# A change to a kernel

A Trainium2 kernel in raw Bass. Each change is traced through the code before it is run; then its result is given, and at the end why.

## The inputs

From the reference program:

~~~python
D_MODEL = 1024
BATCH = 1
SEQ = 256
DEPTH = 1
DEC_BATCH = 8
DEC_SEQ = 4
PAST_LEN = 2048
PAGE_SIZE = 128
D_PLE = 256
MIX_A = D_MODEL // 2
MIX_B = D_MODEL - MIX_A
H_A = 4
DV_A = MIX_A // H_A
DK_A = DV_A // 2
H_B = 4
DV_B = MIX_B // H_B
DK_B = DV_B
N_EXPERTS = 32
TOP_K = 4
D_FF = D_MODEL
SWIGLU_LIMIT = 7.0
SWIGLU_ALPHA = 1.702
CHUNK = 64
EXPERT_BLOCK = 128
LN_EPS = 1e-5
NORM_EPS = 1e-6
LB_FLOOR = 1e-20
DEEPNORM_ALPHA = (2 * DEPTH) ** 0.25
DEEPNORM_BETA = (8 * DEPTH) ** -0.25
SPLIT_SIZES = (H_A * DK_A, H_A * DK_A, MIX_A, MIX_A, H_A, H_A, H_B * DK_B, H_B * DK_B, MIX_B, MIX_B)
N_IN = sum(SPLIT_SIZES)
SPLIT_POINTS = tuple(int(s) for s in np.cumsum(SPLIT_SIZES)[:-1])
kernel_name = 'mlstm_hgrn2_moe_deepnorm_step'
~~~

The reference program's inputs, by name, type and shape:

~~~text
x_prompt: float32 [1, 256, 1024]
x_sample: float32 [8, 4, 1024]
state_mlstm_C: float32 [1, 8, 4, 64, 128]
state_mlstm_n: float32 [1, 8, 4, 64]
state_mlstm_m: float32 [1, 8, 4]
state_hgrn_S: float32 [1, 8, 4, 128, 128]
p_prompt: float32 [1, 1, 256, 256]
p_sample: float32 [1, 8, 4, 256]
ln_in_g: float32 [1024]
ln_in_b: float32 [1024]
w_in: float32 [1, 1024, 3592]
mlstm_ig_bias: float32 [1, 4]
mlstm_fg_bias: float32 [1, 4]
mlstm_norm_g: float32 [1, 512]
hgrn_lb_logits: float32 [1, 512]
hgrn_norm_g: float32 [1, 512]
w_out: float32 [1, 1024, 1024]
ln1_g: float32 [1, 1024]
ln1_b: float32 [1, 1024]
w_router: float32 [1, 1024, 32]
b_router: float32 [1, 32]
w_gate: float32 [1, 32, 1024, 1024]
b_gate: float32 [1, 32, 1024]
w_up: float32 [1, 32, 1024, 1024]
b_up: float32 [1, 32, 1024]
w_down: float32 [1, 32, 1024, 1024]
b_down: float32 [1, 32, 1024]
w_ple_gate: float32 [1, 1024, 1024]
w_ple_proj: float32 [1, 256, 1024]
ln2_g: float32 [1, 1024]
ln2_b: float32 [1, 1024]
~~~

## The kernel

This version passes the check below. Parts that the changes do not touch are left out, as marked.

~~~python
from contextlib import ExitStack
import numpy as np
import concourse.bass as bass
from concourse import mybir
F32 = mybir.dt.float32
BF16 = mybir.dt.bfloat16
I32 = mybir.dt.int32
U32 = mybir.dt.uint32
U8 = mybir.dt.uint8
ALU = mybir.AluOpType
ACT = mybir.ActivationFunctionType
AX_X = mybir.AxisListType.X
P = 128
D = 1024
# ... lines 15 to 20 stand in the diff
DKA, DV = 64, 128
NE, TOPK = 32, 4
DPLE = 256
BLK = 64
NPAIR = NE // 2
NXP = (NT * TOPK - 1) // BLK // 2 + 1
# ... lines 27 to 29 left out
ALPHA = 2.0 ** 0.25
LN_EPS, NORM_EPS, LB_FLOOR = 1e-5, 1e-6, 1e-20
STATE_PAIR0, N_STATES = 1, 6
# ... lines 33 to 39 stand in the diff
LEVELS = [1, 2, 4, 8, 16, 32, 64]
# ... lines 41 to 49 left out
NWIDE = len(PLACES)
# ... lines 51 to 57 stand in the diff
    f = np.zeros((P, CF_W), np.float32)
# ... lines 59 to 62 left out
        f[h, CF_HEAD + h * P:CF_HEAD + (h + 1) * P] = 1.0
# ... lines 64 to 69 stand in the diff
        m[:, 1 + n] = (p // (2 * half) == t // (2 * half)) & (p % (2 * half) < half) & (t % (2 * half) >= half)
# ... lines 71 to 79 left out
def trunk_step(nc, a, o):
    w_in = a["w_in"][0].rearrange("(kt p) n -> p kt n", p=P)
    w_out = a["w_out"][0].rearrange("(kt p) n -> kt p n", p=P)
    w_pg = a["w_ple_gate"][0].rearrange("(p kt) n -> kt p n", p=P)
# ... lines 84 to 89 stand in the diff
    with ExitStack() as ctx:
        place = {}
        free = [-(-nc.sbuf_base // 32) * 32]
        def sb(name, shape, dt=F32):
            size = {F32: 4, I32: 4, U32: 4, BF16: 2, U8: 1}[dt]
            for n in shape[1:]:
                size *= n
            place[name] = (free[0], free[0] + size)
            free[0] += -(-size // 32) * 32
            return nc.alloc_sbuf_tensor_at(name, shape, dt, offset=place[name][0])
        def over(name, shape, first, skip, until, dt=F32):
            at, size = place[first][0] + skip, {F32: 4, BF16: 2}[dt]
            for n in shape[1:]:
                size *= n
            assert at + size <= place[until][1], (name, at + size - place[until][1])
            return nc.alloc_sbuf_tensor_at(name, shape, dt, offset=at)
# ... lines 106 to 109 left out
        S = Semaphores()
# ... lines 111 to 117 stand in the diff
        masks = sb("masks", [P, (2 + len(LEVELS)) * P], U8)
        eps = sb("eps", [P, 4])
        lns = sb("lns", [P, 3, 2, 6])
        mv = sb("mv", [P, 3, 4])
        w_if = sb("w_if", [P, KT, 2 * H])
        w_r = sb("w_r", [P, KT, NE])
        br = sb("br", [P, NE])
        G = sb("G", [P, H, NT])
# ... lines 126 to 128 left out
        T = [sb("T0", [P, H, NT])]
        EM = sb("EM", [P, H, NT])
# ... lines 131 to 137 left out
        rows = sb("rows", [H, 6, NT])
# ... lines 139 to 152 left out
        logit = sb("logit", [P, NE])
        top_v = sb("top_v", [P, 3, 8])
        top_i = sb("top_i", [P, 3, 8], U32)
        top_f = sb("top_f", [P, 3, 8])
        neg_v = sb("neg_v", [P, 3])
        gsum = sb("gsum", [P, 3])
        gate = sb("gate", [P, 3, TOPK])
        oneh = sb("oneh", [P, 3, TOPK, NE])
        pick = sb("pick", [P, 3, NE])
        ex = sb("ex", [P, 4, NE])
        row_of = sb("row_of", [P, 3, NE + 1])
# ... lines 164 to 170 left out
        xb_s = sb("xb_s", [3 * NS, D], BF16)
        n_old = nc.alloc_sbuf_tensor_at("n_old", [P, H * DKA], F32, offset=place["xb_s"][0])[3 * NS:3 * NS + NSEQ, :]
        ident_b, ident_s = sb("ident_b", [P, P], BF16), sb("ident_s", [3 * NS, NS], BF16)
# ... lines 174 to 188 left out
        sp_s, cp_s, np_s = view(T[3], 0, 512), view(T[3], 512, 256), view(T[3], 768, H * DKA)[0:1, :]
        p_in = view(V, 0, 3 * DPLE).rearrange("p (i d) -> p i d", i=3)
# ... lines 191 to 201 stand in the diff
        y_s = over("y_s", [P, D], "G", 32768, "EM")
        GT = [over(f"GT{n}", [P, NT], "AB", 1152 * n, "AB") for n in range(3)]
        OH = over("OH", [P, 3, 4 * BLK], "AA", 3072, "AA", BF16)
        GW = over("GW", [P, 3, 2 * BLK], "AA", 0, "AA")
        xT2 = over("xT2", [P, KT, NT], "T1", 0, "T2")
        ple = over("ple", [P, 3, D], "S0", 8 * D, "C0")
        ple_w = [over("ple_w0", [P, D], "C0", 4 * D, "C0"), over("ple_w1", [P, D], "T3", 0, "T3")]
        ps = ctx.enter_context(nc.psum_tensor("ps", [P, 8, 512], F32))
# ... lines 210 to 215 left out
        def wide_full(t):
            place_n = PLACES[t % NWIDE]
            before = len(range(2 * place_n, PRE, RING)) if place_n < 6 else 0
# ... lines 219 to 224 stand in the diff
        iota = cf[:, CF_IOTA:CF_IOTA + NE]
        seq_of = cf[0:NS, CF_SEQ:CF_SEQ + NSEQ]
# ... lines 227 to 230 left out
        def scores(buf, part=P):
# ... lines 232 to 234 left out
        def value(i, n, rows=P):
# ... lines 236 to 241 left out
        def columns(i, half, bank):
            if i < 2:
                return [(ps[:, bank, :], slice(half * 512, (half + 1) * 512))]
            return [(ps[NS * q:NS * q + NS, bank, 0:256], slice(q * 256, (q + 1) * 256)) for q in (2 * half, 2 * half + 1)]
        def out_bank(i, half):
            return 2 * i + half if i < 2 else 4
# ... lines 248 to 250 left out
        rows_iota = cf[:, CF_IOTA:CF_IOTA + BLK]
        N_VB = 2 * H
        block = ctx.enter_context(nc.Block())
        @block.sync
# ... lines 255 to 261 stand in the diff
                    sp.dma_start(cf[:, :], a["const_f"]).then_inc(S["const_in"], 16)
            def wide_free(t, j=None):
                if t < NWIDE:
                    place_n = PLACES[t]
                    if place_n == 6:
                        return sp.wait_ge(S["x_norm"], 6)
# ... lines 268 to 277 left out
            def ring_load(src, split):
# ... lines 279 to 281 left out
                dst = ring[:, s, :].rearrange("p (k n) -> p k n", k=2) if split else ring[:, s, :]
# ... lines 283 to 300 left out
            extra = sp.value_load(n_exti[0:1, 0:1], min_val=0, max_val=NXP)
            with sp.If(extra > 0):
                with sp.Fori(0, NXP) as j:
                    with sp.If(extra > j):
                        e = [sp.value_load(blk_ei[0:1, bass.ds(j * 2 + (NE + q), 1)], min_val=0, max_val=NE - 1)
                             for q in range(2)]
# ... lines 307 to 316 stand in the diff
                pool.dma_start(gains[:, 1, :], a["hgrn_norm_g"][0].rearrange("(h d) -> d h", d=P)).then_inc(S["vec_in"], 16)
# ... lines 318 to 321 left out
                pool.wait_ge(S["ln_var"], 1)
                for n, name in enumerate(("b_gate", "b_up", "b_down")):
                    pool.dma_start(view(T[n], 0, D)[0:NE, :], a[name][0]).then_inc(S["bias_in"], 16)
                pool.dma_start(flat(T[3]), a["const_m"]).then_inc(S["mask_in"], 16)
                for i, (_, r) in enumerate(TILES):
                    pool.dma_start(p_in[0:r, i, :], p_src[i]).then_inc(S["p_in"], 16)
# ... lines 328 to 333 stand in the diff
                    g, hh = h // 2, h % 2
                    pool.dma_start(C0[64 * hh:64 * hh + 64, :, g, :],
# ... lines 336 to 342 stand in the diff
# ... lines 343 to 360 left out
            nc.gpsimd.tensor_tensor(C0[:, :, :, :], C0[:, :, :, :],
# ... lines 362 to 373 stand in the diff
# ... lines 374 to 393 left out
            with nc.allow_non_contiguous_dma(reason="small states laid out by partition"):
# ... lines 395 to 397 left out
                pool.dma_start(o[4][0].rearrange("b h -> h b"), rows[:, 3, NP - 1:NP]).then_inc(S["st_out"], 16)
                pool.dma_start(o[8][0].rearrange("b h -> h b"), rows[:, 3, NP + TS - 1:NT:TS]).then_inc(S["st_out"], 16)
                pool.dma_start(o[9][0].rearrange("b h d v -> d (b h) v"),
                               S0[:, :, :, :].rearrange("p b h v -> p (b h) v")).then_inc(S["st_out"], 16)
# ... lines 402 to 412 stand in the diff
            def slot_ready(n):
# ... lines 414 to 432 stand in the diff
                if c >= 27:
                    pe.wait_ge(S["gb_ok"], c - 26)
                elif c >= 2:
# ... lines 436 to 656 left out
            def prompt_states_a():
                for h in range(H):
                    g, lo = h // 2, 64 * (h % 2)
                    for i in range(2):
                        last = mm(ps[lo:lo + 64, 6, g * DV:(g + 1) * DV], KAt[:, i, h * DKA:(h + 1) * DKA],
                                  value(i, h)[:, 0:DV], start=i == 0, stop=i == 1)
                state_done(last)
                for i in range(2):
                    mm(ps[0:1, 3, 0:H * DKA], ones[:, 0:1], KAt[:, i, :], start=i == 0, stop=i == 1)
                last = mm(ps[3 * NS:3 * NS + NSEQ, 3, H * DKA:2 * H * DKA], seq_of, KAt[0:NS, 2, :], start=True, stop=True)
                state_done(last)
# ... lines 668 to 681 left out
            def route(i):
                t0, r = TILES[i]
                pe.wait_ge(S["xT_ok"], 8 + 2 * i)
# ... lines 685 to 723 stand in the diff
                if u == 0:
# ... lines 725 to 727 left out
                    pe.wait_ge(S["cb_added"], 5 * (PLE_PAIR0 + n if n < KT else PLE_LAST))
# ... lines 729 to 825 left out
            def later_rows(p, n):
                g = p // 2 + 1
                pe.wait_ge(S["OH_ok"], g + 1)
                if n < 2:
                    pe.wait_ge(S["cb_added"], 5 * p)
# ... lines 831 to 834 left out
# ... lines 835 to 840 stand in the diff
# ... lines 841 to 847 left out
                if p < GATHERS and k == KT - 1:
                    for n in range(1, 4):
# ... lines 850 to 860 stand in the diff
# ... lines 861 to 887 left out
            extra = pe.value_load(n_exti[0:1, 0:1], min_val=0, max_val=NXP)
            with pe.If(extra > 0):
                with pe.Fori(0, NXP) as j:
                    with pe.If(extra > j):
# ... lines 892 to 904 left out
                        pe.wait_ge(S["hTe_ok"], j * 2 + (2 * NPAIR + 2))
                        products(p, 2 * KT, 4, lambda k, q: hTe[:, k, 64 * q:64 * q + 64], 2, sel[0], nothing, S["y_mm"])
                        pe.wait_ge(S["GT_ok"], j + (NPAIR + 1))
                        pe.wait_ge(S["y_ok"], j + (NPAIR + 1))
                        for n in range(5):
# ... lines 910 to 915 stand in the diff
            def f(out, in_, func, **kw):
# ... lines 917 to 930 stand in the diff
                norm_scale(i, i + 1)
                if i:
                    copy_xT(i - 1, 0, 6)
# ... lines 934 to 947 left out
            for c, (buf, j) in enumerate(dest):
# ... lines 949 to 1013 left out
                if c == 25:
                    act.wait_ge(S["ssB_ok"], 9)
# ... lines 1016 to 1034 stand in the diff
            f(T[0][:, :, NP:NT], T[0][:, :, NP:NT], ACT.Exp).then_inc(S["kd_exp"], 1)
# ... lines 1036 to 1047 left out
            def gates(i):
                r = TILES[i][1]
                act.wait_ge(S["top_ok"], i + 1)
                f(gate[0:r, i, :], top_v[0:r, i, 0:TOPK], ACT.Exp, bias=neg_v[0:r, i:i + 1],
                  accum_out=gsum[0:r, i:i + 1]).then_inc(S["gate_exp"], 1)
            copy_xT(0, 6, 0)
            norm_scale(1, 5)
# ... lines 1055 to 1066 stand in the diff
                gates(i)
            def copy_rows(n, dst, src):
                act.wait_ge(S["rows_mm"], n + 1)
                f(dst, src.rearrange("p (k s) -> p k s", k=dst.shape[1]), ACT.Copy).then_inc(S["xTe_ok"], 1)
# ... lines 1071 to 1081 left out
            def copy_y(p):
                act.wait_ge(S["y_mm"], p * 4 + 4)
                f(y_s[:, :], ps[:, 4:6, :].rearrange("p b n -> p (b n)"), ACT.Copy).then_inc(S["y_ok"], 1)
            for n in range(2):
                copy_rows(n, xTe[0][:, 4 * n:4 * n + 4, 0:128], ps[:, n, :])
            for p in range(NPAIR):
                if p >= 1:
                    copy_y(p - 1)
# ... lines 1090 to 1096 stand in the diff
                swish(p)
# ... lines 1098 to 1112 left out
            extra = act.value_load(n_exti[0:1, 0:1], min_val=0, max_val=NXP)
# ... lines 1114 to 1129 left out
        def _(dve):
            step = Steps(dve, S["dve_steps"])
            tt, ts, stt = nc.vector.tensor_tensor, nc.vector.tensor_scalar, nc.vector.scalar_tensor_tensor
# ... lines 1133 to 1170 stand in the diff
            step(nc.vector.memset(oneh[:, :, :, :], 0.0))
            step(nc.vector.memset(AB[:, :, :, :], 0.0))
            step(nc.vector.memset(ABs[:, :, :], 0.0))
# ... lines 1174 to 1180 stand in the diff
            step(nc.vector.memset(gate[:, :, :], 0.0))
            step(nc.vector.memset(row_of[:, :, :], -1.0))
# ... lines 1183 to 1186 left out
            for n in range(3):
                b, part = view(T[n], 0, D)[0:NE, :], view(T[3], 0, D)[0:NE, :]
# ... lines 1189 to 1405 left out
            gs = G[:, :, NP:NT].rearrange("p h (b t) -> p h b t", b=NSEQ)
            tt(T[0][:, :, NP:NT].rearrange("p h (b t) -> p h b t", b=NSEQ),
               gs[:, :, :, TS - 1:TS].to_broadcast([P, H, NSEQ, TS]), gs, ALU.subtract).then_inc(S["kd_sub"], 1)
# ... lines 1409 to 1420 stand in the diff
            dve.wait_ge(S["kat_mm"], 1)
            norm(0, 4)
            for i, (_, r) in enumerate(TILES):
                src = ps[0:r, 5 + i // 2, (i % 2) * 256:(i % 2) * 256 + 256]
                tt(KAt[0:r, i, :].rearrange("p (h d) -> p h d", h=H), src.rearrange("p (h d) -> p h d", h=H),
                   cols[0:r, i, 1, :].unsqueeze(2).to_broadcast([r, H, DKA]), ALU.mult).then_inc(S["kat_ok"], 1)
            mixer_residual(1)
            dve.wait_ge(S["kbt_mm"], 1)
# ... lines 1429 to 1455 stand in the diff
                   row_of[:, :, 4 * g:4 * g + 4].unsqueeze(3).to_broadcast([P, 3, 4, BLK]), ALU.is_equal).then_inc(S["OH_ok"], 1)
            def gate_matrix(p):
                c0 = 2 * BLK * (p % 2)
                dve.wait_ge(S["OH_ok"], p // 2 + 1)
                tt(GW[:, :, :].rearrange("p i (e s) -> p i e s", e=2),
                   OH[:, :, c0:c0 + 2 * BLK].rearrange("p i (e s) -> p i e s", e=2),
                   gate_of[:, :, 2 * p:2 * p + 2].unsqueeze(3).to_broadcast([P, 3, 2, BLK]), ALU.mult).then_inc(S["GW_ok"], 1)
            def selector(p, buf):
# ... lines 1464 to 1478 stand in the diff
                dve.wait_ge(S["sg_ok"], p + 1)
                tt(g_s[:, :], g_s[:, :], h_s[:, :], ALU.mult).then_inc(S["gs_ok"], 1)
            def up_half(p):
                dve.wait_ge(S["gs_ok"], p + 1)
                for half in range(2):
                    dve.wait_ge(S["up_mm"], p * 4 + (2 * half + 2))
                    c = slice(half * 512, (half + 1) * 512)
                    ts(h_s[:, c], ps[:, 2 + half, :], LIMIT, -LIMIT, ALU.min, ALU.max).then_inc(S["u_ok"], 1)
                    dve.wait_ge(S["u_ok"], p * 2 + (half + 1))
                    stt(by_row(y_s[:, :])[:, 64 * half:64 * half + 64, :], h_s[:, c].rearrange("r (p k) -> r p k", k=KT), 1.0,
# ... lines 1489 to 1515 stand in the diff
                step(ts(gate[0:r, i, :], gate[0:r, i, :], gsum[0:r, i:i + 1], None, ALU.mult))
# ... lines 1517 to 1531 left out
            step(ts(ext[:, 0, 0:NXP], iota[:, 0:NXP], 2.0, None, ALU.mult))
            step(tt(ext[:, 1, 0:NXP], ext[:, 0, 0:NXP], ex[:, 1, NE - 1:NE].to_broadcast([P, NXP]), ALU.is_lt))
# ... lines 1534 to 1540 stand in the diff
# ... lines 1541 to 1564 left out
                if 1 <= p and p + 1 < NPAIR:
                    dve.wait_ge(S["y_mm"], 4 * p)
# ... lines 1567 to 1573 stand in the diff
                    with dve.If(extra > j):
                        dve.wait_ge(S["cb_added"], j * 5 + 5 * NPAIR)
# ... lines 1576 to 1589 left out
                        dve.wait_ge(S["GW_ok"], j + (NPAIR + 1))
                        dve.sem_inc(S["OH_ok"], 1)
                        tt(sel[0][:, :, :], cf[0:3 * NE, CF_PMOD:CF_PMOD + BLK].unsqueeze(1).to_broadcast([3 * NE, 2, BLK]),
                           blk_e[0:3 * NE, bass.ds(j * 2 + NE, 2)].unsqueeze(2).to_broadcast([3 * NE, 2, BLK]),
                           ALU.is_equal).then_inc(S["sel_ok"], 1)
# ... lines 1595 to 1602 stand in the diff
                norm_apply(i, 7 + i)
# ... lines 1604 to 1626 left out
~~~

## The check

Each version is built for the chip and then run in the instruction-level simulator with its race detector on. The run must end, and the outputs must be finite and agree with the reference within bounds. A version can fail by a data race, a semaphore race, a deadlock, NaN or inf, wrong values, a read of memory that it has not written, or a refusal by the build. The simulator fills memory that was never written with NaN and refuses most reads of bytes that still belong to an earlier tile. The race detector takes semaphore waits and drains, with what follows from them, as order. Queue order serves between TensorE's matmuls and transposes, except in the row-tile case below; on another engine it does not order a compute instruction's write after an earlier compute instruction's read, whatever the distance. It also counts as data races, when nothing orders them, two engines on one PSUM bank and 32-partition quadrant, reads included; two matmuls from different row tiles of one tiling mode into one bank and quadrant; and two Pool instructions in which different Q7 cores both read or both write the same 16 partitions, the cores being counted from each operand's start partition. A wait on an engine's compute instruction covers its earlier compute instructions. Most reads of SBUF or PSUM bytes last written under another tensor's name are refused, padding included.

## Change 1, to the kernel above

~~~diff
--- before.py
+++ after.py
@@ -15,6 +15,7 @@
 KT = D // P
 NP, NSEQ, TS = 256, 8, 4
 NS = NSEQ * TS
+QW = D // 4
 NT = NP + NS
 TILES = [(0, P), (P, P), (NP, NS)]
 H = 4
@@ -33,7 +34,9 @@
 PER_PAIR = 2
 PLE_PAIR0, PLE_LAST = 5, 14
 UNITS = [(0, (0,)), (0, (1,)), (1, (0,)), (1, (1,)), (2, (0, 1))]
-ROUTE_BANKS = (7, 2, 4)
+ROUTE_BANKS = (7, 2, 0)
+ROW_BANKS = (7, 2)
+RANK_BANK, STAT_BANK = 4, 3
 CB_BANKS = (6, 7, 6, 7, 6)
 GATHERS = NPAIR - 2
 LIMIT, SWIGLU_ALPHA = 7.0, 1.702
@@ -51,7 +54,8 @@
 PER = 3 * KT
 USED_PER = PER - 6
 CF_IDENT, CF_ONES, CF_TRI, CF_HEAD, CF_PMOD, CF_IOTA, CF_SEQ = 0, 128, 256, 384, 896, 1024, 1088
-CF_W = 1096
+CF_SAME, CF_TRI4, CF_QUARTER = 1096, 1224, 1352
+CF_W = 1356
 def constant_arrays():
     p = np.arange(P)[:, None]
     t = np.arange(P)[None, :]
@@ -64,6 +68,9 @@
     f[:, CF_PMOD:CF_PMOD + BLK] = p % NE
     f[:, CF_IOTA:CF_IOTA + BLK] = np.arange(BLK)
     f[:, CF_SEQ:CF_SEQ + NSEQ] = (p // TS) == np.arange(NSEQ)
+    f[:, CF_SAME:CF_SAME + P] = p % NS == t % NS
+    f[:, CF_TRI4:CF_TRI4 + P] = t % NS >= p
+    f[:, CF_QUARTER:CF_QUARTER + 4] = p // NS == np.arange(4)
     m = np.zeros((P, 2 + len(LEVELS), P), np.float32)
     m[:, 0] = p == t
     for n, half in enumerate(LEVELS):
@@ -84,6 +91,8 @@
     w_pp = a["w_ple_proj"][0].rearrange("(kt p) n -> kt p n", p=P)
     w_ex = [a[n].rearrange("l e (p kw k2) n -> (l e) kw p (k2 n)", p=P, k2=2) for n in ("w_gate", "w_up", "w_down")]
     x_src = [a["x_prompt"][0, 0:P, :], a["x_prompt"][0, P:NP, :], a["x_sample"].rearrange("b t d -> (b t) d")]
+    def quarters(rows):
+        return [rows[:, q * QW:(q + 1) * QW] for q in range(4)]
     p_src = [a["p_prompt"][0, 0, 0:P, :], a["p_prompt"][0, 0, P:NP, :],
              a["p_sample"].rearrange("l b t d -> (l b t) d")]
     y_dst = [o[0][0, 0:P, :], o[0][0, P:NP, :], o[1].rearrange("b t d -> (b t) d")]
@@ -111,7 +120,8 @@
         slot_full = [S[f"slot_full{n}"] for n in range(RING)]
         more_full = [S[f"more_full{n}"] for n in range(2)]
         ring = sb("ring", [P, RING, D])
-        xs = sb("xs", [P, 3, D])
+        xs, xq = sb("xs", [P, 2, D]), sb("xq", [P, QW])
+        lnq, ln_q = sb("lnq", [P, 4, 6]), sb("ln_q", [P, 2, QW])
         ln_g, ln_b = sb("ln_g", [P, D]), sb("ln_b", [P, D])
         xT = sb("xT", [P, KT, NT])
         cf = sb("cf", [P, CF_W])
@@ -191,11 +201,13 @@
         more = [nc.alloc_sbuf_tensor_at(f"more{n}", [P, 2, D], F32, offset=place[b][0]) for n, b in enumerate(("ln_g", "xT"))]
         assert place["ln_b"][1] - place["ln_g"][0] >= 8 * D and place["xT"][1] - place["xT"][0] >= 8 * D
         ln2_g, ln2_b = over("ln2_g", [P, D], "S0", 0, "S0"), over("ln2_b", [P, D], "S0", 4 * D, "S0")
-        x1 = over("x1", [P, 3, D], "G", 20480, "EM")
+        x1, x1q = over("x1", [P, 2, D], "G", 20480, "EM"), over("x1q", [P, QW], "G", 28672, "EM")
+        rest_q = over("rest_q", [P, QW], "G", 29696, "EM")
         rests = over("rests", [P, 2, D], "G", 12288, "EM")
         xb = over("xb", [P, 2, 3, D], "G", 0, "EM", BF16)
-        xb_m = over("xb_m", [NS, D], "G", 32768, "EM", BF16)
+        xbq = over("xbq", [P, 3, QW], "G", 32768, "EM", BF16)
         xTe = [over("xTe0", [P, KT, 4 * BLK], "G", 12288, "EM"), over("xTe1", [P, KT, 4 * BLK], "V", 0, "V")]
+        xT4 = over("xT4", [P, KT, 4, NS], "T3", 0, "T3")
         g_s = over("g_s", [P, D], "G", 20480, "EM")
         h_s = over("h_s", [P, D], "G", 24576, "EM")
         hTe = over("hTe", [P, KT, 2 * BLK], "G", 28672, "EM")
@@ -219,6 +231,12 @@
             return 16 * (before + t // NWIDE + 1)
         def by_row(t):
             return t.rearrange("r (k p) -> r p k", k=KT)
+        def natural(t):
+            return t.rearrange("r (p k) -> r p k", k=KT)
+        def tokens(i):
+            return xs[:, i, :] if i < 2 else xq[:, :]
+        def normed(i):
+            return x1[:, i, :] if i < 2 else x1q[:, :]
         ident = cf[:, CF_IDENT:CF_IDENT + P]
         ones = cf[:, CF_ONES:CF_ONES + P]
         tri = cf[:, CF_TRI:CF_TRI + P]
@@ -255,7 +273,15 @@
         def _(sp):
             used = [0]
             for i, (_, r) in enumerate(TILES):
-                sp.dma_start(xs[0:r, i, :], x_src[i]).then_inc(S[f"x_in{i}"], 16)
+                if i < 2:
+                    sp.dma_start(xs[:, i, :], x_src[i]).then_inc(S[f"x_in{i}"], 16)
+                else:
+                    for q, x in enumerate(quarters(x_src[2])):
+                        sp.dma_start(xq[q * NS:(q + 1) * NS, :], x).then_inc(S["x_in2"], 16)
+                    for n, v in enumerate(("ln_in_g", "ln_in_b")):
+                        for q in range(4):
+                            sp.dma_start(ln_q[q * NS:(q + 1) * NS, n, :],
+                                         a[v][q * QW:(q + 1) * QW].partition_broadcast(NS)).then_inc(S["lnq_in"], 16)
                 if i == 0:
                     sp.dma_start(ln_g[:, :], a["ln_in_g"].partition_broadcast(P)).then_inc(S["ln1_in"], 16)
                     sp.dma_start(ln_b[:, :], a["ln_in_b"].partition_broadcast(P)).then_inc(S["ln1_in"], 16)
@@ -307,10 +333,19 @@
                         extra_weights(j, e)
             for i, (_, r) in enumerate(TILES):
                 sp.wait_ge(S["x_norm"], 7 + i)
-                sp.dma_start(y_dst[i], xs[0:r, i, :]).then_inc(S["y_out"], 16)
-            sp.wait_ge(S["y_out"], 48)
+                if i < 2:
+                    sp.dma_start(y_dst[i], xs[:, i, :]).then_inc(S["y_out"], 16)
+                else:
+                    for q, y in enumerate(quarters(y_dst[2])):
+                        sp.dma_start(y, xq[q * NS:(q + 1) * NS, :]).then_inc(S["y_out"], 16)
+            sp.wait_ge(S["y_out"], 16 * 6)
         @block.gpsimd
         def _(pool):
+            def load_quarters(g, b):
+                for n, v in enumerate((g, b)):
+                    for q in range(4):
+                        pool.dma_start(ln_q[q * NS:(q + 1) * NS, n, :],
+                                       a[v][0, q * QW:(q + 1) * QW].partition_broadcast(NS)).then_inc(S["lnq_next"], 16)
             with nc.allow_non_contiguous_dma(reason="small vectors laid out by partition"):
                 pool.dma_start(lb[:, 0, :], a["hgrn_lb_logits"][0].rearrange("(h d) -> d h", d=P)).then_inc(S["vec_in"], 16)
                 pool.dma_start(gains[:, 0, :], a["mlstm_norm_g"][0].rearrange("(h d) -> d h", d=P)).then_inc(S["vec_in"], 16)
@@ -328,6 +363,7 @@
                 pool.wait_ge(S["x_norm"], 3)
                 pool.dma_start(ln_g[:, :], a["ln1_g"][0].partition_broadcast(P)).then_inc(S["ln2_in"], 16)
                 pool.dma_start(ln_b[:, :], a["ln1_b"][0].partition_broadcast(P)).then_inc(S["ln2_in"], 16)
+                load_quarters("ln1_g", "ln1_b")
                 pool.wait_ge(S["slots_used"], 8)
                 pool.dma_start(n_old, a["state_mlstm_n"][0].rearrange("b h d -> b (h d)")).then_inc(S["n_in"], 16)
                 for h in range(H):
@@ -336,7 +372,7 @@
                                    a["state_mlstm_C"][0, :, h].rearrange("b d v -> d b v")).then_inc(S["state_in"], 16)
                 pool.dma_start(S0[:, :, :, :].rearrange("p b h v -> p (b h) v"),
                                a["state_hgrn_S"][0].rearrange("b h d v -> d (b h) v")).then_inc(S["state_in"], 16)
-                pool.dma_start(w_r[:, :, :], a["w_router"][0].rearrange("(p kt) n -> p kt n", p=P)).then_inc(S["router_in"], 16)
+                pool.dma_start(w_r[:, :, :], a["w_router"][0].rearrange("(kt p) n -> p kt n", p=P)).then_inc(S["router_in"], 16)
                 pool.dma_start(br[:, :], a["b_router"][0].partition_broadcast(P)).then_inc(S["router_in"], 16)
             pool.wait_ge(S["lvl_mm"], 8)
             nc.gpsimd.memset(qi_w[:, :, :], 0.0).then_inc(S["qi_zero"], 1)
@@ -362,12 +398,11 @@
                                     dec_a.rearrange("p g b -> p b g").unsqueeze(3).to_broadcast([P, NSEQ, 2, DV]),
                                     ALU.mult).then_inc(S["old_ok"], 1)
             def rest(i, q):
-                r = TILES[i][1]
                 pool.wait_ge(S["part_ok"], 3 * i + q + 1)
-                out = rests[0:r, i % 2, :]
-                p = (xb_s[0:NS, :], xb_m[:, :])[q] if i == 2 else xb[:, i, q, :]
-                nc.gpsimd.tensor_tensor(out, out if q else x1[0:r, i, :], p, ALU.subtract).then_inc(S["rest_ok"], 1)
-            for i in range(3):
+                out = rests[:, i, :]
+                nc.gpsimd.tensor_tensor(natural(out), natural(out if q else x1[:, i, :]), by_row(xb[:, i, q, :]),
+                                        ALU.subtract).then_inc(S["rest_ok"], 1)
+            for i in range(2):
                 for q in range(2):
                     rest(i, q)
             pool.wait_ge(S["out_mm"], 6)
@@ -402,11 +437,14 @@
             pool.wait_ge(S["st_out"], 16 * 14)
             pool.dma_start(ln2_g[:, :], a["ln2_g"][0].partition_broadcast(P)).then_inc(S["ln3_in"], 16)
             pool.dma_start(ln2_b[:, :], a["ln2_b"][0].partition_broadcast(P)).then_inc(S["ln3_in"], 16)
+            pool.wait_ge(S["x_norm"], 6)
+            load_quarters("ln2_g", "ln2_b")
             for n in range(KT + DPLE // P):
                 if n >= 2:
                     pool.wait_ge(S["ple_mm"], 5 * (n - 1))
                 pool.dma_start(ple_w[n % 2][:, :], w_pg[n] if n < KT else w_pp[n - KT]).then_inc(S[f"ple_w_in{n % 2}"], 16)
             pool.wait_ge(S["ln3_in"], 32)
+            pool.wait_ge(S["lnq_next"], 16 * 16)
         @block.tensor
         def _(pe):
             mm = nc.tensor.matmul
@@ -414,19 +452,23 @@
                 pe.wait_ge(slot_full[n % RING], 16 * (n // RING + 1))
             pe.wait_ge(S["const_in"], 16)
             def transpose_x(i, first, bank0, x):
-                r = TILES[i][1]
                 for q in range(2):
                     n = first + 2 * i + q
                     if n >= 2:
                         pe.wait_ge(S["xT_ok"], n - 1)
-                    dst = ps[:, bank0 + q, 0:4 * r].rearrange("p (k t) -> p k t", k=4)
-                    for k in range(4):
-                        c = 4 * q + k
-                        last = nc.tensor.transpose(dst[:, k, :], x[0:r, i, c * P:(c + 1) * P], ident[0:r, 0:r])
+                    for k in range(4 if i < 2 else 1):
+                        c = 4 * q + k if i < 2 else q
+                        last = nc.tensor.transpose(ps[:, bank0 + q, k * P:(k + 1) * P], x[:, c * P:(c + 1) * P], ident)
                     last.then_inc(S["xt_mm"], 1)
+            def row_stats(n):
+                pe.wait_ge(S["lnq_ok"], n)
+                mm(ps[:, STAT_BANK, 0:24], cf[:, CF_SAME:CF_SAME + P], lnq[:, :, :].rearrange("p q s -> p (q s)"),
+                   start=True, stop=True).then_inc(S["lnq_mm"], 1)
             for i in range(3):
+                if i == 2:
+                    row_stats(1)
                 pe.wait_ge(S["x_norm"], i + 1)
-                transpose_x(i, 0, 6, xs)
+                transpose_x(i, 0, 6, tokens(i))
             pe.wait_ge(S["xT_ok"], 6)
             def project(c, group, j):
                 bank = c % 2
@@ -685,39 +727,56 @@
                 if i == 0:
                     pe.wait_ge(S["router_in"], 32)
                     pe.wait_ge(S["kbt_ok"], 3)
-                if i == 2:
-                    pe.wait_ge(S["r1_ok"], 6)
                 for k in range(KT):
-                    last = mm(ps[0:r, ROUTE_BANKS[i], 0:NE], xT[:, k, t0:t0 + r], w_r[:, k, :],
-                              start=k == 0, stop=k == KT - 1)
+                    x = xT[:, k, t0:t0 + r] if i < 2 else xT4[:, k, :, :].rearrange("p q t -> p (q t)")
+                    last = mm(ps[:, ROUTE_BANKS[i], 0:NE], x, w_r[:, k, :], start=k == 0, stop=k == KT - 1)
                 last.then_inc(S["router_mm"], 1)
             def transpose_normed(i):
                 pe.wait_ge(S["x_norm"], 4 + i)
                 if i == 0:
                     pe.wait_ge(S["r1_ok"], 2)
-                transpose_x(i, 6, 0, x1)
+                transpose_x(i, 6, 0, normed(i))
+            def rank(i, j, earlier, rhs, width):
+                c, rj = P + i * NE, TILES[j][1]
+                mm(ps[:, RANK_BANK, c:c + width], earlier[0:rj, :], rhs, start=j == 0, stop=j == i < 2)
+            def prompt_ranks():
+                pe.wait_ge(S["pick_ok"], 2)
+                for i in range(2):
+                    for j in range(i + 1):
+                        rank(i, j, tri if j == i else ones, pick[:, j, :], NE)
+                for j in range(2):
+                    rank(2, j, ones, pick[:, j, :].unsqueeze(1).to_broadcast([P, 2, NE]), 2 * NE)
+            def sample_ranks():
+                pe.wait_ge(S["pick_ok"], 3)
+                rank(2, 2, cf[:, CF_TRI4:CF_TRI4 + P], pick[0:NS, 2, :], NE)
+                mm(ps[:, RANK_BANK, P + 3 * NE:P + 4 * NE], ones[0:NS, :], pick[0:NS, 2, :],
+                   start=False, stop=True).then_inc(S["rank_mm"], 1)
+            def sample_rows():
+                pe.wait_ge(S["partq_ok"], 3)
+                pe.wait_ge(S["logits_ok"], 2)
+                for q in range(4):
+                    for n in range(3):
+                        last = mm(ps[n * NS:(n + 1) * NS, ROW_BANKS[q // 2], (q % 2) * QW:(q % 2 + 1) * QW],
+                                  ident_b[:, q * NS:(q + 1) * NS], xbq[:, n, :], start=True, stop=True)
+                    if q % 2:
+                        last.then_inc(S["row_mm"], 1)
             project_out(0)
             transpose_keys_a()
             project_out(1)
             transpose_keys_b()
             transpose_normed(0)
             project_out(2)
+            transpose_normed(1)
+            row_stats(2)
             route(0)
-            transpose_normed(1)
+            transpose_normed(2)
             route(1)
+            route(2)
+            prompt_ranks()
+            sample_rows()
+            sample_ranks()
             prompt_states_b()
-            transpose_normed(2)
-            route(2)
-            def ranks():
-                pe.wait_ge(S["pick_ok"], 3)
-                for i, (_, r) in enumerate(TILES):
-                    for j in range(i + 1):
-                        rj = TILES[j][1]
-                        mm(ps[:, 4, P + i * NE:P + (i + 1) * NE], (tri if j == i else ones)[0:rj, :], pick[0:rj, j, :],
-                           start=j == 0, stop=j == i)
-                for j, (_, r) in enumerate(TILES):
-                    last = mm(ps[:, 4, P + 3 * NE:P + 4 * NE], ones[0:r, :], pick[0:r, j, :], start=j == 0, stop=j == 2)
-                last.then_inc(S["rank_mm"], 1)
+            prompt_states_a()
             def ple_product(n, u):
                 i, halves = UNITS[u]
                 t0, r = TILES[i]
@@ -835,6 +894,7 @@
                 gather(xTe[g % 2], 4 * (p % 2) + n, 1, 6 + n % 2, 0, 256)
             def beside_up(p, k):
                 if p == 0 and k in (1, 3):
+                    pe.wait_ge(S["OH_ok"], 1)
                     gather(xTe[0], 2 * (k - 1), 4, 4 + k // 2, 128, 128)
                 if p < GATHERS and k == 5:
                     later_rows(p, 0)
@@ -850,11 +910,9 @@
                         later_rows(p, n)
                 if p == PLE_LAST and 1 <= k <= 5:
                     ple_product(KT, k - 1)
-            pe.wait_ge(S["xT_ok"], 12)
-            prompt_states_a()
-            ranks()
-            pe.wait_ge(S["part_ok"], 9)
-            pe.wait_ge(S["OH_ok"], 1)
+            pe.wait_ge(S["part_ok"], 6)
+            pe.wait_ge(S["rows_ok2"], 2)
+            pe.wait_ge(S["OH_first"], 1)
             for n in range(2):
                 gather(xTe[0], 4 * n, 4, n, 0, 128)
             for p in range(NPAIR):
@@ -910,6 +968,7 @@
                             if n >= 2:
                                 pe.wait_ge(S["cb_added"], j * 5 + (5 * NPAIR + n - 1))
                             combine_unit(n, GT[0])
+            row_stats(3)
         @block.scalar
         def _(act):
             step = Steps(act, S["act_steps"])
@@ -917,14 +976,19 @@
                 return nc.scalar.activation(out, in_, func, **kw)
             def norm_scale(i, n):
                 act.wait_ge(S["ln_var"], n)
-                r = TILES[i][1]
-                f(mv[0:r, i, 2:3], mv[0:r, i, 1:2], ACT.Sqrt, bias=eps[0:r, 0:1]).then_inc(S["ln_std"], 1)
+                f(mv[:, i, 2:3], mv[:, i, 1:2], ACT.Sqrt, bias=eps[:, 0:1]).then_inc(S["ln_std"], 1)
             def copy_xT(i, first, bank0):
                 t0, r = TILES[i]
                 for q in range(2):
                     act.wait_ge(S["xt_mm"], first + 2 * i + q + 1)
-                    f(xT[:, 4 * q:4 * q + 4, t0:t0 + r], ps[:, bank0 + q, 0:4 * r].rearrange("p (k t) -> p k t", k=4),
-                      ACT.Copy).then_inc(S["xT_ok"], 1)
+                    src = ps[:, bank0 + q, 0:4 * r].rearrange("p (k t) -> p k t", k=4)
+                    if i < 2:
+                        dst = xT[:, 4 * q:4 * q + 4, t0:t0 + r]
+                    elif first == 0:
+                        dst = xT[:, q:KT:2, t0:t0 + r]
+                    else:
+                        dst, src = xT4[:, q:KT:2, :, :], src.unsqueeze(2).to_broadcast([P, 4, 4, NS])
+                    f(dst, src, ACT.Copy).then_inc(S["xT_ok"], 1)
             act.wait_ge(S["setup"], 1)
             f(sums[:, 0:1], eps[:, 0:1], ACT.Sqrt)
             for i in range(3):
@@ -1016,19 +1080,19 @@
                     f(fac[:, 9:18], sums[:, 9:18], ACT.Sqrt, scale=1.0 / DV, bias=eps[:, 1:2]).then_inc(S["rB_ok"], 1)
             act.wait_ge(S["ssB_ok"], 9)
             def part(i, q):
-                r = TILES[i][1]
                 if q:
-                    act.wait_ge(S["rest_ok"], 2 * i + q)
+                    act.wait_ge(*((S["rest_ok"], 2 * i + q) if i < 2 else (S["restq_ok"], q)))
                 else:
                     act.wait_ge(S["x_norm"], 4 + i)
-                src = rests[0:r, i % 2, :] if q else x1[0:r, i, :]
-                if i == 2:
-                    last = f(xb_s[q * NS:(q + 1) * NS, :], src, ACT.Copy)
-                    if q == 1:
-                        last = f(xb_m[:, :], src, ACT.Copy)
+                if i < 2:
+                    f(by_row(xb[:, i, q, :]), natural(rests[:, i, :] if q else x1[:, i, :]), ACT.Copy).then_inc(S["part_ok"], 1)
                 else:
-                    last = f(xb[:, i, q, :], src, ACT.Copy)
-                last.then_inc(S["part_ok"], 1)
+                    f(xbq[:, q, :], rest_q[:, :] if q else x1q[:, :], ACT.Copy).then_inc(S["partq_ok"], 1)
+            def copy_sample_rows():
+                for n in range(2):
+                    act.wait_ge(S["row_mm"], n + 1)
+                    f(by_row(xb_s[:, :])[:, 64 * n:64 * n + 64, :], natural(ps[0:3 * NS, ROW_BANKS[n], :]),
+                      ACT.Copy).then_inc(S["rows_ok2"], 1)
             for h in range(H):
                 f(T[0][:, h, 0:NP], G[:, h, 0:NP], ACT.Exp, scale=-1.0, bias=G[:, h, NP - 1:NP]).then_inc(S["kd_exp"], 1)
             act.wait_ge(S["kd_sub"], 1)
@@ -1055,12 +1119,13 @@
             part(1, 0)
             copy_xT(1, 6, 0)
             norm_scale(2, 6)
+            part(2, 0)
+            copy_xT(2, 6, 0)
             part(1, 1)
-            part(2, 0)
-            part(1, 2)
-            copy_xT(2, 6, 0)
             part(2, 1)
             part(2, 2)
+            part(1, 2)
+            copy_sample_rows()
             state_out(0)
             state_out(1)
             for i in range(3):
@@ -1090,7 +1155,8 @@
                     if p == PLE_LAST:
                         for i, (_, r) in enumerate(TILES):
                             act.wait_ge(S["ple_added"], 5 * KT)
-                            f(ple[0:r, i, :], ple[0:r, i, :], ACT.Sigmoid).then_inc(S["ple_sig"], 1)
+                            w = D if i < 2 else QW
+                            f(ple[:, i, 0:w], ple[:, i, 0:w], ACT.Sigmoid).then_inc(S["ple_sig"], 1)
                 else:
                     for n in range(2):
                         copy_gates(n, 6 + n)
@@ -1133,38 +1199,50 @@
             step(nc.vector.memset(eps[:, 0:1], LN_EPS))
             step(nc.vector.memset(eps[:, 1:2], NORM_EPS))
             nc.vector.memset(eps[:, 2:3], 1.0).then_inc(S["setup"], 1)
+            def tile_stats(i):
+                x = tokens(i)
+                for q in range(2 if i < 2 else 1):
+                    step(nc.vector.bn_stats(lns[:, i, q, :], x[:, q * 512:(q + 1) * 512] if i < 2 else x))
+            def spread_stats():
+                tt(lnq[:, :, :], lns[:, 2, 0:1, :].to_broadcast([P, 4, 6]),
+                   cf[:, CF_QUARTER:CF_QUARTER + 4].unsqueeze(2).to_broadcast([P, 4, 6]), ALU.mult).then_inc(S["lnq_ok"], 1)
             def norm_stats(i, n):
-                r = TILES[i][1]
-                x = xs[0:r, i, :]
-                for q in range(2):
-                    step(nc.vector.bn_stats(lns[0:r, i, q, :], x[:, q * 512:(q + 1) * 512]))
+                if i == 2:
+                    dve.wait_ge(S["lnq_mm"], n // 3)
                 if n > 3:
                     dve.wait_ge(S["ln_std"], n - 3)
-                nc.vector.bn_aggr(mv[0:r, i, 0:2], lns[0:r, i, :, :].rearrange("p q s -> p (q s)")).then_inc(S["ln_var"], 1)
+                stats = lns[:, i, :, :].rearrange("p q s -> p (q s)") if i < 2 else ps[:, STAT_BANK, 0:24]
+                nc.vector.bn_aggr(mv[:, i, 0:2], stats).then_inc(S["ln_var"], 1)
             def norm_apply(i, n):
-                r = TILES[i][1]
-                x = xs[0:r, i, :]
+                x = tokens(i)
                 dve.wait_ge(S["ln_var"], n)
-                g, b = (ln_g, ln_b) if n < 7 else (ln2_g, ln2_b)
-                step(stt(x, x, mv[0:r, i, 0:1], g[0:r, :], ALU.subtract, ALU.mult))
+                if i == 2:
+                    dve.wait_ge(*((S["lnq_in"], 128) if n == 3 else (S["lnq_next"], 128 * (n // 3 - 1))))
+                    g, b = ln_q[:, 0, :], ln_q[:, 1, :]
+                else:
+                    g, b = (ln_g[:, :], ln_b[:, :]) if n < 7 else (ln2_g[:, :], ln2_b[:, :])
+                step(stt(x, x, mv[:, i, 0:1], g, ALU.subtract, ALU.mult))
                 dve.wait_ge(S["ln_std"], n)
-                step(nc.vector.reciprocal(mv[0:r, i, 3:4], mv[0:r, i, 2:3]))
-                if 4 <= n < 7:
-                    last = stt(by_row(x1[0:r, i, :]), x.rearrange("r (p k) -> r p k", k=KT), mv[0:r, i, 3:4],
-                               b[0:r, :].rearrange("r (p k) -> r p k", k=KT), ALU.mult, ALU.add)
-                else:
-                    last = stt(x, x, mv[0:r, i, 3:4], b[0:r, :], ALU.mult, ALU.add)
-                last.then_inc(S["x_norm"], 1)
+                step(nc.vector.reciprocal(mv[:, i, 3:4], mv[:, i, 2:3]))
+                stt(normed(i) if 4 <= n < 7 else x, x, mv[:, i, 3:4], b, ALU.mult, ALU.add).then_inc(S["x_norm"], 1)
                 dve.wait_ge(S["x_norm"], n)
             def norm(i, n):
+                tile_stats(i)
+                if i == 2:
+                    spread_stats()
                 norm_stats(i, n)
                 norm_apply(i, n)
             for i in range(3):
-                dve.wait_ge(S[f"x_in{i}"], 16)
-                norm_stats(i, i + 1)
+                if i == 2:
+                    dve.wait_ge(S["const_in"], 16)
+                dve.wait_ge(S[f"x_in{i}"], 16 if i < 2 else 64)
                 if i == 0:
+                    tile_stats(0)
+                    norm_stats(0, 1)
                     dve.wait_ge(S["ln1_in"], 32)
-                norm_apply(i, i + 1)
+                    norm_apply(0, 1)
+                else:
+                    norm(i, i + 1)
             step(nc.vector.memset(flat(reset), 1.0))
             step(nc.vector.memset(reset[:, :, 0:1], 0.0))
             step(nc.vector.memset(reset[:, :, NP:NT:TS], 0.0))
@@ -1174,7 +1252,6 @@
             step(nc.vector.memset(m0[:, 0:1], 0.0))
             step(nc.vector.memset(pick[:, :, :], 0.0))
             step(nc.vector.memset(qn[:, :, :], 0.0))
-            dve.wait_ge(S["const_in"], 16)
             step(nc.vector.tensor_copy(blk_e[:, 0:NE], iota))
             step(nc.vector.tensor_copy(ident_b[:, :], ident))
             step(tt(ident_s[:, :], cf[0:3 * NS, CF_PMOD:CF_PMOD + NS], cf[0:3 * NS, CF_IOTA:CF_IOTA + NS], ALU.is_equal))
@@ -1409,12 +1486,14 @@
             dve.wait_ge(S["kd_exp"], H + 1)
             tt(T[0][:, :, :], T[0][:, :, :], KB[:, :, :], ALU.mult).then_inc(S["kd_ok"], 1)
             def mixer_residual(i):
-                r = TILES[i][1]
-                for half in range(2):
-                    dve.wait_ge(S["out_mm"], 2 * i + half + 1)
-                    for new, c in columns(i, half, out_bank(i, half)):
-                        last = stt(xs[0:r, i, c], xs[0:r, i, c], ALPHA, new, ALU.mult, ALU.add)
-                    last.then_inc(S["r1_ok"], 1)
+                if i == 2:
+                    dve.wait_ge(S["out_mm"], 6)
+                    stt(xq[:, :], xq[:, :], ALPHA, ps[:, 4, 0:QW], ALU.mult, ALU.add).then_inc(S["r1_ok"], 2)
+                else:
+                    for half in range(2):
+                        dve.wait_ge(S["out_mm"], 2 * i + half + 1)
+                        for new, c in columns(i, half, out_bank(i, half)):
+                            stt(xs[:, i, c], xs[:, i, c], ALPHA, new, ALU.mult, ALU.add).then_inc(S["r1_ok"], 1)
                 dve.wait_ge(S["r1_ok"], 2 * i + 2)
             dve.wait_ge(S["ln2_in"], 32)
             mixer_residual(0)
@@ -1429,27 +1508,32 @@
             norm(1, 5)
             mixer_residual(2)
             norm(2, 6)
-            for i, (_, r) in enumerate(TILES):
+            def select(i):
                 dve.wait_ge(S["router_mm"], i + 1)
-                tt(logit[0:r, :], ps[0:r, ROUTE_BANKS[i], 0:NE], br[0:r, :], ALU.add).then_inc(S["logits_ok"], 1)
+                tt(logit[:, :], ps[:, ROUTE_BANKS[i], 0:NE], br[:, :], ALU.add).then_inc(S["logits_ok"], 1)
                 dve.wait_ge(S["logits_ok"], i + 1)
-                step(nc.vector.max(top_v[0:r, i, :], logit[0:r, :]))
-                step(nc.vector.max_index(top_i[0:r, i, :], top_v[0:r, i, :], logit[0:r, :]))
-                ts(neg_v[0:r, i:i + 1], top_v[0:r, i, 0:1], -1.0, None, ALU.mult).then_inc(S["top_ok"], 1)
-                step(nc.vector.tensor_copy(top_f[0:r, i, :], top_i[0:r, i, :]))
-                step(tt(oneh[0:r, i, :, :], iota[0:r, :].unsqueeze(1).to_broadcast([r, TOPK, NE]),
-                        top_f[0:r, i, 0:TOPK].unsqueeze(2).to_broadcast([r, TOPK, NE]), ALU.is_equal))
-                nc.vector.tensor_reduce(pick[0:r, i, :], oneh[0:r, i, :, :].rearrange("p k e -> p e k"),
+                step(nc.vector.max(top_v[:, i, :], logit[:, :]))
+                step(nc.vector.max_index(top_i[:, i, :], top_v[:, i, :], logit[:, :]))
+                step(nc.vector.tensor_copy(top_f[:, i, :], top_i[:, i, :]))
+                step(tt(oneh[:, i, :, :], iota.unsqueeze(1).to_broadcast([P, TOPK, NE]),
+                        top_f[:, i, 0:TOPK].unsqueeze(2).to_broadcast([P, TOPK, NE]), ALU.is_equal))
+                nc.vector.tensor_reduce(pick[:, i, :], oneh[:, i, :, :].rearrange("p k e -> p e k"),
                                         axis=AX_X, op=ALU.add).then_inc(S["pick_ok"], 1)
-            dve.wait_ge(S["st_mm"], 3)
-            step(nc.vector.tensor_copy(np_s, ps[0:1, 3, 0:H * DKA]))
-            tt(n_old, n_old, ps[3 * NS:3 * NS + NSEQ, 3, H * DKA:2 * H * DKA], ALU.add).then_inc(S["n_ok"], 1)
+            def rest_of_samples(q):
+                dve.wait_ge(S["partq_ok"], q + 1)
+                tt(rest_q[:, :], rest_q[:, :] if q else x1q[:, :], xbq[:, q, :], ALU.subtract).then_inc(S["restq_ok"], 1)
+            select(0)
+            rest_of_samples(0)
+            select(1)
+            rest_of_samples(1)
+            select(2)
             dve.wait_ge(S["rank_mm"], 1)
-            step(tt(row_of[:, :, 0:NE], ps[:, 4, P:P + 3 * NE].rearrange("p (i e) -> p i e", i=3), pick[:, :, :], ALU.mult))
+            step(tt(row_of[:, :, 0:NE], ps[:, RANK_BANK, P:P + 3 * NE].rearrange("p (i e) -> p i e", i=3), pick[:, :, :], ALU.mult))
             step(ts(row_of[:, :, 0:NE], row_of[:, :, 0:NE], -1.0, None, ALU.add))
-            for q in (1, 2):
-                step(nc.vector.tensor_copy(row_of[q * NS:(q + 1) * NS, 2, :], row_of[0:NS, 2, :]))
-            step(nc.vector.tensor_copy(ex[:, 3, :], ps[:, 4, P + 3 * NE:P + 4 * NE]))
+            def one_hot_half(half):
+                return tt(OH[:, :, half * P:(half + 1) * P].rearrange("p i (e s) -> p i e s", e=2),
+                          rows_iota.unsqueeze(1).unsqueeze(1).to_broadcast([P, 3, 2, BLK]),
+                          row_of[:, :, 2 * half:2 * half + 2].unsqueeze(3).to_broadcast([P, 3, 2, BLK]), ALU.is_equal)
             def one_hot(g):
                 tt(OH[:, :, :].rearrange("p i (e s) -> p i e s", e=4),
                    rows_iota.unsqueeze(1).unsqueeze(1).to_broadcast([P, 3, 4, BLK]),
@@ -1464,15 +1548,16 @@
                 b = 2 * p
                 tt(buf[:, :, :], cf[0:3 * NE, CF_PMOD:CF_PMOD + BLK].unsqueeze(1).to_broadcast([3 * NE, 2, BLK]),
                    blk_e[0:3 * NE, b:b + 2].unsqueeze(2).to_broadcast([3 * NE, 2, BLK]), ALU.is_equal).then_inc(S["sel_ok"], 1)
-            def add_shares(p):
+            def add_shares(p, after=None):
                 for n in range(5):
                     dve.wait_ge(S["cb_mm"], p * 5 + (n + 1))
-                    i, halves = (n // 2, (n % 2,)) if n < 4 else (2, (0, 1))
-                    r = TILES[i][1]
-                    for half in halves:
-                        for new, c in columns(i, half, CB_BANKS[n]):
-                            last = tt(xs[0:r, i, c], xs[0:r, i, c], new, ALU.add)
-                    last.then_inc(S["cb_added"], 1)
+                    i, half = (n // 2, n % 2) if n < 4 else (2, 0)
+                    c = slice(half * 512, (half + 1) * 512) if i < 2 else slice(0, QW)
+                    x = tokens(i)[:, c]
+                    tt(x, x, ps[:, CB_BANKS[n], 0:512 if i < 2 else QW], ALU.add).then_inc(S["cb_added"], 1)
+                    if after and n in (1, 3, 4):
+                        dve.wait_ge(S["cb_added"], p * 5 + (n + 1))
+                        after(i)
             def gate_half(p):
                 dve.wait_ge(S["gate_mm"], p * 4 + 4)
                 ts(g_s[:, :], ps[:, 0:2, :].rearrange("p b n -> p (b n)"), LIMIT, None, ALU.min).then_inc(S["gl_ok"], 1)
@@ -1489,27 +1574,34 @@
                         g_s[:, c].rearrange("r (p k) -> r p k", k=KT), ALU.add, ALU.mult).then_inc(S["h_ok"], 1)
             def ple_take(n):
                 for u, (i, halves) in enumerate(UNITS):
-                    r = TILES[i][1]
                     dve.wait_ge(S["ple_mm"], 5 * n + u + 1)
                     if n == KT:
                         dve.wait_ge(S["ple_sig"], i + 1)
-                    for new, c in (v for half in halves for v in columns(i, half, 6 + u % 2)):
-                        if n == 0:
-                            last = nc.vector.tensor_copy(ple[0:r, i, c], new)
-                        else:
-                            last = tt(ple[0:r, i, c], ple[0:r, i, c], new, ALU.mult if n == KT else ALU.add)
+                    c = slice(halves[0] * 512, halves[0] * 512 + 512) if i < 2 else slice(0, QW)
+                    new, sum_ = ps[:, 6 + u % 2, 0:512 if i < 2 else QW], ple[:, i, c]
+                    if n == 0:
+                        last = nc.vector.tensor_copy(sum_, new)
+                    else:
+                        last = tt(sum_, sum_, new, ALU.mult if n == KT else ALU.add)
                     last.then_inc(S["ple_added"], 1)
             def add_embeds():
                 dve.wait_ge(S["ple_added"], 5 * (KT + 1))
                 for i, (_, r) in enumerate(TILES):
-                    step(tt(xs[0:r, i, :], xs[0:r, i, :], ple[0:r, i, :], ALU.add))
+                    step(tt(tokens(i), tokens(i), ple[:, i, 0:D if i < 2 else QW], ALU.add))
             def sample_add(n):
                 dve.wait_ge(S["vb_used"], n + 1 if n < H else 2 * n - 2)
                 old = S0[:, :, n, :] if n < H else C0[:, :, n - H, :]
                 dve.wait_ge(S["old_ok"], 2)
                 tt(old, old, ps[:, 4:6, :].rearrange("p q (b v) -> p (q b) v", b=4), ALU.add).then_inc(S["sample_added"], 1)
-            one_hot(0)
+            one_hot_half(0).then_inc(S["OH_first"], 1)
+            step(nc.vector.tensor_copy(ex[:, 3, :], ps[:, RANK_BANK, P + 3 * NE:P + 4 * NE]))
             selector(0, sel[0])
+            for i, (_, r) in enumerate(TILES):
+                ts(neg_v[0:r, i:i + 1], top_v[0:r, i, 0:1], -1.0, None, ALU.mult).then_inc(S["top_ok"], 1)
+            one_hot_half(1).then_inc(S["OH_ok"], 1)
+            dve.wait_ge(S["st_mm"], 3)
+            step(nc.vector.tensor_copy(np_s, ps[0:1, 3, 0:H * DKA]))
+            tt(n_old, n_old, ps[3 * NS:3 * NS + NSEQ, 3, H * DKA:2 * H * DKA], ALU.add).then_inc(S["n_ok"], 1)
             dve.wait_ge(S["gate_exp"], 3)
             for i, (_, r) in enumerate(TILES):
                 step(nc.vector.reciprocal(gsum[0:r, i:i + 1], gsum[0:r, i:i + 1]))
@@ -1534,7 +1626,7 @@
             step(nc.vector.tensor_reduce(ext[:, 2, 0:1], ext[:, 1, 0:NXP], axis=AX_X, op=ALU.add))
             nc.vector.tensor_copy(n_exti[:, :], ext[:, 2, 0:1]).then_inc(S["pos_ok"], 1)
             for i, (_, r) in enumerate(TILES):
-                step(ts(xs[0:r, i, :].rearrange("r (p k) -> r p k", k=KT), by_row(x1[0:r, i, :]), ALPHA, None, ALU.mult))
+                step(ts(tokens(i), normed(i), ALPHA, None, ALU.mult))
             for p in range(NPAIR):
                 if p == 0:
                     dve.wait_ge(S["gt_mm"], 1)
@@ -1567,7 +1659,7 @@
                     selector(p + 1, sel[(p + 1) % 2])
                 if PLE_PAIR0 <= p < PLE_PAIR0 + KT:
                     ple_take(p - PLE_PAIR0)
-            add_shares(NPAIR - 1)
+            add_shares(NPAIR - 1, tile_stats)
             extra = dve.value_load(n_exti[0:1, 0:1], min_val=0, max_val=NXP)
             with dve.If(extra > 0):
                 with dve.Fori(0, NXP) as j:
@@ -1595,8 +1687,11 @@
                         gate_half(j + NPAIR)
                         up_half(j + NPAIR)
                         add_shares(j + NPAIR)
+                dve.wait_ge(S["cb_added"], extra * 5 + 5 * NPAIR)
+                for i in range(3):
+                    tile_stats(i)
+            spread_stats()
             dve.wait_ge(S["ln3_in"], 32)
-            dve.wait_ge(S["cb_added"], extra * 5 + 5 * NPAIR)
             for i in range(3):
                 norm_stats(i, 7 + i)
             for i in range(3):
~~~

### Trace

1. The hunks in order:
 - Constants: QW=256, `ROUTE_BANKS` (7,2,0), `ROW_BANKS` (7,2), `RANK_BANK` 4, `STAT_BANK` 3, three more `cf` blocks.
 - Buffers: the sample tile becomes `xq` [128,256], holding quarter q on partitions 32q. New `lnq`, `ln_q`, `x1q`, `rest_q`, `xbq`, `xT4`; `xb_m` goes.
 - SP: quartered loads and stores (`x_in2` 64, `lnq_in` 128, `y_out` 96).
 - Pool: `load_quarters` twice (`lnq_next`), `w_r` as `(kt p)`, `rest` for i<2.
 - PE: `row_stats`, 128-wide transposes, split ranks, `sample_rows`, `prompt_states_a` behind the ranks, `OH_first` before the first gathers.
 - ACT: `copy_xT` to `xT4`, parts to `xbq`, `copy_sample_rows`, new order.
 - DVE: split statistics, `select`, half one-hots, the `np_s`/`n_old` reads moved down, final statistics moved.

2. Statistics. `spread_stats` gives lnq[p,q,s] = lns[p,2,0,s] where p//32==q. CF_SAME sums rows equal mod 32, so every row of `ps[:, 3, 0:24]` holds four groups of six. `bn_aggr` waits `lnq_mm` n//3 = 1, 2, 3, and `row_stats(1..3)` gives exactly those. Only one PSUM input is taken.

3. Does the first round deadlock? ACT `norm_scale(2,3)` needs `lnq_mm` 1. PE reaches it after the tile 1 transposes, which wait `xT_ok` 1 and 2. ACT gives those in its i=1 trip, so the chain moves.

4. `ln_q`: SP writes it under 128 increments. The first `load_quarters` follows `x_norm` 3, and the second follows `x_norm` 6. DVE waits 128 at n=6 and 256 at n=9. The second batch cannot begin before the n=6 read, so 128 is met by the first batch only.

5. Layout. Transposing `xq` column chunk c gives x[t, q·256+c·128+p], that is k=2q+c, which matches `q:KT:2`. `x1` is now natural, so `w_r` as `(kt p)` agrees. `w_pg` stays `(p kt)`; the lines that fill `xT2` are left out, but `xb` and `xb_s` keep the permuted order, and `ident_s` (p%32 against column) suits a rebuild from them. No fault can be read here.

6. `xT4` is 8·128·4 = 4096 bytes in T3's 4608. `state_out` later uses `cp_s`/`sp_s` there. ACT first passes `row_mm`, issued after `route(2)`, and a wait covers PE's earlier reads.

7. Ranks in bank 4. i=0 starts and finishes; i=1 starts, then adds. `rank(2,0)` starts over 64 columns, P+64 to P+127, and j=1 adds. `sample_rows` touches only banks 7 and 2, so the bits stay set, and the two sample matmuls add on columns P+64..95 and P+96..127. The Trainium skill says only `first_mm` in that bank × quadrant clears bits; none comes between.

8. `sample_rows`: ident_b columns 32q pick quarter q. The outputs lie at partitions 0, 32, 64, in bank `ROW_BANKS[q // 2]`, columns (q%2)·256. `logits_ok` 2 closes DVE's reads of banks 7 and 2. PE waits `rows_ok2` 2 before any reuse.

9. Order of parts. ACT part(2,0), copy_xT(2), part(1,1) (`rest_ok` 3, from Pool after `part_ok` 4), part(2,1) (`restq_ok` 1), part(2,2) (`restq_ok` 2, after `select(1)`), part(1,2). `select(1)` needs `router_mm` 2, which PE reaches after `xT_ok` 10. No cycle. In-place `rest_q` is rewritten only after `partq_ok` 2, hence after ACT's read.

10. Overlays: x1 ends at G+28672, x1q at 29696, rest_q at 30720, xbq 32768..34304. g_s, h_s, hTe and y_s cover them later, after the `x1` scaling on DVE and the PE rows. `add_shares` and the PLE steps read 128×256 for tile 2, which the quarter layout in `columns` already fills.

11. Final statistics: after the last `add_shares`, each tile's `tile_stats` follows its `cb_added` wait; the extra branch recomputes them. `y_out` totals 16·6.

12. Removed order. The old code read `ps[0:1, 3, ...]` and `ps[3 * NS:3 * NS + NSEQ, 3, ...]` right after `st_mm` 3, before the one-hot, and PE waited `OH_ok` 1 before its gathers. Thus bank 3 was free before pair 0. Now DVE runs `one_hot_half(0)` (`OH_first`), ex copy, selector, `top_ok`, `one_hot_half(1)` (`OH_ok`), and only then these two reads, ending in `n_ok`. PE needs only `OH_first`.

13. Does bank 4's `ex` read suffer likewise? `gather(..., 4 + k // 2, ...)` now follows `pe.wait_ge(S["OH_ok"], 1)`, and the `ex` copy precedes that increment. Closed.

14. Does anything close bank 3? Pair 0's up products fill banks 2 and 3, read as `ps[:, 2 + half, :]`, across all 128 partitions, so quadrants 0 and 3 meet the two DVE reads. Followed back: the gate product needs `xTe_ok`, from ACT `copy_rows`, after `gates`, which need `top_ok`; `sel_ok` 1 comes from `selector(0)`. All precede the moved reads. `OH_ok` 1 inside `beside_up` also precedes them. `n_ok` has no printed PE waiter. An unseen `GW_ok` wait ahead of pair 0's up products would cover it; the middle of the pair loop is left out.

15. Weighing: layouts, counts and the other banks hold. The open place is DVE's late read of bank 3 (`np_s`, `n_old`) against PE's pair 0 up products, with no printed wait past `OH_ok`. The Trainium skill treats two engines on one bank × quadrant as a collision, reads included. The forecast is a PSUM bank race there, tempered by the hidden lines.

Verdict before the run: it fails with a data race (chance of passing: 42 in 100).

### Result

The version deadlocked.

~~~text
DeadlockException: Deadlock detected!
simulate(): machine quiescent with 5 timeline(s) still parked — deadlock:
  Core 0: DVE waits for an instruction of its own.
  The program has branches, so an instruction said to be still to come may never run.
  Core 0: DVE is stuck at I-7889 (EventSemaphore, just before kernel.py:1226): dve_steps (Sem250) is 192 and must be >= 197. DVE I-7890 (Reciprocal, kernel.py:1226) would add 1, but comes 1 instruction after this wait, on the same engine; 4 more instructions would add to it.
  Core 0: ACT is stuck at I-7917 (EventSemaphore, just after kernel.py:976): barrier_Pool_Activation_PE_DVE_SP_release (Sem97) is 0 and must be >= 1. PL I-7926 (EventSemaphore) would add 4, but comes 1 instruction after I-7925, where PL is stuck.
  Core 0: PL is stuck at I-7925 (EventSemaphore): barrier_Pool_Activation_PE_DVE_SP_gather (Sem96) is 2 and must be >= 4. DVE I-7920 (Drain, just after kernel.py:1227) would add 1, but comes 14 instructions after I-7889, where DVE is stuck; 1 more instruction would add to it.
  Core 0: SP is stuck at I-1183 (DMACopy, kernel.py:337): x_norm (Sem121) is 6 and must be >= 7. DVE I-7892 (TensorScalarPtr, kernel.py:1227) would add 1, but comes 2 instructions after I-7889, where DVE is stuck; 2 more instructions would add to it.
  Core 0: PE is stuck at I-7919 (EventSemaphore, just after kernel.py:465): barrier_Pool_Activation_PE_DVE_SP_release (Sem97) is 0 and must be >= 1. PL I-7926 (EventSemaphore) would add 4, but comes 1 instruction after I-7925, where PL is stuck.
~~~

## Trying a fix

DVE waits for `dve_steps` 197 while the count is 192. The wait stands just before the `Reciprocal` of `norm_apply`, so it likely belongs to the preceding `step(stt(...))`. The gap of 5 is the number of `bn_stats` in `for i in range(3): tile_stats(i)` under `dve.If(extra > 0)`: 2 + 2 + 1. `step` counts them while the program is built, but with `extra` 0 the branch is skipped and nothing increments. SP's missing `x_norm` 7 and the barrier waits follow from this. The change set it off by putting `tile_stats` inside the branch. A repair must keep conditional instructions out of the build-time count, yet order them before `spread_stats` and `bn_aggr`. `OH_first`, finished at 1, can count them to 6 inside the branch; hoisting them out would always repeat the statistics.

~~~diff
--- before.py
+++ after.py
@@ -1200,8 +1200,8 @@
             step(nc.vector.memset(eps[:, 1:2], NORM_EPS))
             nc.vector.memset(eps[:, 2:3], 1.0).then_inc(S["setup"], 1)
-            def tile_stats(i):
+            def tile_stats(i, put=step):
                 x = tokens(i)
                 for q in range(2 if i < 2 else 1):
-                    step(nc.vector.bn_stats(lns[:, i, q, :], x[:, q * 512:(q + 1) * 512] if i < 2 else x))
+                    put(nc.vector.bn_stats(lns[:, i, q, :], x[:, q * 512:(q + 1) * 512] if i < 2 else x))
             def spread_stats():
                 tt(lnq[:, :, :], lns[:, 2, 0:1, :].to_broadcast([P, 4, 6]),
@@ -1690,5 +1690,6 @@
                 dve.wait_ge(S["cb_added"], extra * 5 + 5 * NPAIR)
                 for i in range(3):
-                    tile_stats(i)
+                    tile_stats(i, lambda ins: ins.then_inc(S["OH_first"], 1))
+                dve.wait_ge(S["OH_first"], 6)
             spread_stats()
             dve.wait_ge(S["ln3_in"], 32)
~~~

Every remaining printed `step` runs on both paths, so its targets no longer depend on `extra`. In the branch, 1 + 5 increments meet the wait for 6, and PE's wait for `OH_first` 1 is long past, so the later increments are safe. No semaphore is added. The remaining risk is a second fault behind the deadlock, such as the bank 3 overlap of step 14 or wrong values; the run having reached the last norms speaks against the former. Chance of passing: 80 in 100.

The patched version passed the check.

The patched version passed, which confirms that the five skipped increments parked DVE. The patch cures the fault and gives up no part of the change; `OH_first` merely serves a second purpose. The deadlocked run's `extra` was evidently 0, and on the same inputs the patched version does not reach the added increments or the wait for 6 inside the branch, so its pass does not check them. The "must" about a repair was too strict: the five could also stay in the count if the skipped path made five increments too. No other printed `step` stands under a runtime branch.

## Why change 1 failed

A threshold fixed at build may ask for no more increments than every path that reaches its wait supplies; the rule comes from the code and the message. Before the change the `bn_stats` stood in `norm_stats`, after the branch, and ran either way. A chip would hang too: the Trainium skill names unsatisfiable semaphore waits as a cause of hangs.

The trace in hindsight. Step 11 went wrong: "the extra branch recomputes them" checked what is recomputed, not how it is counted. It did not ask what a `step` inside `dve.If` does to the count when the branch is skipped. Step 15's "layouts, counts and the other banks hold" repeats the miss: the count on `dve_steps` does not hold. The diff prints `step(nc.vector.bn_stats(...))`, the call under the `If`, and `step(stt(...))` after it. `Steps(dve, S["dve_steps"])` names one counter. The body of `Steps` is left out; that it counts at build is read from the gap of 5 and borne out by the patch. The printed branch work uses named semaphores and `sem_inc`.

Step 15, building on steps 12 and 14, forecast a bank 3 race. The patched version keeps those late reads of `np_s` and `n_old` unchanged, and no race was reported there, so some order holds; the printed lines do not show which.

Step 8's "before any reuse" goes beyond the printed lines: `prompt_states_b()` and `prompt_states_a()` are issued before the `rows_ok2` wait. The latter writes banks 6 and 3, and the former's banks are not printed. The patched version keeps that order, and no race was reported there.

Step 7's "only `first_mm`" is too narrow: a PE transpose of 1- or 2-byte elements also clears the bank's bits. None is issued between those rank matmuls, so the step's conclusion stands.

To carry over. When a helper that increments a build-time running count is moved or called inside a runtime branch, add up its increments on the skipped path and compare them with the next wait on that counter after the branch.
